# A change to a kernel

A Trainium2 kernel in raw Bass. Each change is traced through the code before it is run; then its result is given, and at the end why.

## The inputs

From the reference program:

~~~python
D_MODEL = 2048
BATCH = 1
SEQ = 512
DEPTH = 1
CTX_LEN = 256
GRID_W = 64
N_DIR = 2
D_MIX = D_MODEL
SSD_WIDTH = D_MIX // 2
GDN_WIDTH = D_MIX - SSD_WIDTH
SSD_HEAD_DIM = 64
SSD_HEADS = SSD_WIDTH // SSD_HEAD_DIM
SSD_GROUPS = 2
SSD_HEADS_PER_GROUP = SSD_HEADS // SSD_GROUPS
SSD_STATE = 128
SSD_CONV_DIM = SSD_WIDTH + 2 * SSD_GROUPS * SSD_STATE
GDN_HEAD_DIM = 128
GDN_HEADS = GDN_WIDTH // GDN_HEAD_DIM
GDN_CONV_DIM = 3 * GDN_WIDTH
CONV_K = 5
CHUNK = 128
EPS = 1e-6
OFF_XBC = D_MIX
OFF_DT = OFF_XBC + SSD_CONV_DIM
OFF_QKV = OFF_DT + N_DIR * SSD_HEADS
OFF_BETA = OFF_QKV + GDN_CONV_DIM
OFF_ALPHA = OFF_BETA + N_DIR * GDN_HEADS
IN_DIM = OFF_ALPHA + N_DIR * GDN_HEADS
DEPTH_2 = 2
PLE_DIM = 256
N_EVEN = (DEPTH_2 + 1) // 2
N_ODD = DEPTH_2 // 2
CHUNK_2 = 64
CONV_W = 4
A_DK = 128
A_WIDTH = D_MODEL // 2
A_HEADS = A_WIDTH // A_DK
A_DV = A_WIDTH // A_HEADS
A_QK = A_HEADS * A_DK
B_WIDTH = D_MODEL // 2
B_BLOCK = 128
B_BLOCKS = B_WIDTH // B_BLOCK
LRU_C = 8.0
def setup_inputs(seed=0):
    out = dict(first_inputs(seed))
    for name, value in second_inputs(seed + 1).items():
        if name != "x":
            out[name + "_2"] = value
    return out
def setup_inputs(seed=0):
    import zlib
    import numpy as np
    out = dict(_drawn_inputs(seed))
    spreads = {}
    factors = {'ctx': 3.457,
     'c_ctx': 4.806,
     'b_ada': 4.068,
     'post_norm_w': 3.183,
     'conv_ssd_b': 6.318,
     'ssd_d': 4.496,
     'ssd_norm_w': 3.596,
     'gdn_norm_w': 6.105,
     'e_norm_2': 4.794,
     'a_lb_logits_2': 8.0,
     'a_norm_2': 8.0,
     'b_conv_b_2': 3.45,
     'b_b_r_2': 8.0,
     'b_b_i_2': 5.551,
     'o_norm_2': 6.565,
     'c_conv_b_2': 200.0,
     'c_b_i_2': 64.0,
     'c_norm_2': 30.631,
     'ple_norm_2': 39.088,
     'final_norm_2': 20.534}
    for name, (base, spread) in spreads.items():
        noise = np.random.default_rng([zlib.crc32(name.encode()), seed]).standard_normal(out[name].shape)
        drawn = base * np.exp(spread * noise) if base else spread * noise
        out[name] = jnp.asarray(drawn.astype(out[name].dtype))
    for name, factor in factors.items():
        out[name] = (out[name] * factor).astype(out[name].dtype)
    return out
~~~

## The kernel

This version passes the check below. Parts that the changes do not touch are left out, as marked.

~~~python
from contextlib import ExitStack
import numpy as np
import concourse.bass as bass
from concourse import mybir
F32 = mybir.dt.float32
F32R = mybir.dt.float32r
ALU = mybir.AluOpType
ACT = mybir.ActivationFunctionType
AX = mybir.AxisListType
EXP_LN = "natural_log_exp_and_others"
P = 128
D = 2048
KD = D // P
LAT = 512
CTX = 256
TOK = CTX + LAT
GRID_W = 64
EPS = 1e-6
CHUNKS = TOK // P
# ... lines 20 to 25 left out
        before = nc.snapshot_sems()
# ... lines 27 to 30 left out
def stay_busy(pe, bank, tile, count):
    for _ in range(count):
        pe.matmul(bank[:, 0:P], tile[:], tile[:], start=True, stop=True)
class Sig:
    def __init__(self, sem, per=1, base=0):
        self.sem, self.per, self.base = sem, per, base
    def value(self, it, n):
        return it * self.per + (self.base + n)
# ... lines 39 to 78 left out
    ident, ones, neg = consts["ident"], consts["ones"], consts["neg"]
    with ExitStack() as ctx:
        def sb(name, *shape):
            return ctx.enter_context(nc.sbuf_tensor("gdn_" + name, [P, *shape], F32))
# ... lines 83 to 85 left out
        bank = [ctx.enter_context(nc.psum_tensor(f"gdn_bank{i}", [P, 512], F32)) for i in range(8)]
# ... lines 87 to 126 left out
        z_loaded, stored = sem("z_loaded"), sem("stored")
        squared, sums, norm_ln, inv_norm, normed = sem("squared"), sem("sums"), sem("norm_ln"), sem("inv_norm"), sem("normed")
# ... lines 129 to 866 left out
GW = HPG * SSD_P
# ... lines 868 to 874 left out
ROWS = [
    [("b_ada", 48), ("pre_norm_w", 16), ("post_norm_w", 16), ("conv_ssd_b", 12), ("ssd_norm_w", 8), ("gdn_norm_w", 1)],
    [("conv_ssd_w", 60), ("c_conv_w_2", 64)],
    [("conv_gdn_w", 120)],
    [("e_norm_2", 16), ("o_norm_2", 16), ("final_norm_2", 16), ("ple_norm_2", 32), ("a_norm_2", 8), ("c_norm_2", 16),
     ("b_conv_b_2", 8), ("b_b_r_2", 8), ("b_b_i_2", 8)],
# ... lines 881 to 895 left out
def columns(cols, name, lo=0, n=None):
    for t, tile in enumerate(ROWS):
        at = 0
        for key, rows in tile:
# ... lines 900 to 904 left out
def opening_stage(nc, a, consts, cols, vec, x, x_inv, c_act, c_pad, u, tok, rows, sq, sum_sq, w_small, w_parts, h_dram, kept, raw, w, lead):
    GROUP = 4
    WIDE = GROUP * P
    TILES = TOK // P
    RING, ROWS_IN = len(w), 4
# ... lines 910 to 914 left out
    with ExitStack() as ctx:
        def sb(name, *shape, dt=F32):
            return ctx.enter_context(nc.sbuf_tensor("mod_" + name, [P, *shape], dt))
        def sem(name):
            return nc.alloc_semaphore("mod_" + name)
        ident, ones = consts["ident"], consts["ones"]
# ... lines 921 to 928 left out
        acc = [ctx.enter_context(nc.psum_tensor(f"mod_acc{i}", [P, WIDE], F32)) for i in range(2)]
# ... lines 930 to 934 left out
        c_loaded, c_set, w_in = sem("c_loaded"), sem("c_set"), [sem(f"w_in{i}") for i in range(RING)]
# ... lines 936 to 939 left out
        normed, hi_set, lo_set = sem("normed"), sem("hi_set"), sem("lo_set")
# ... lines 941 to 1137 left out
        def _(dve):
# ... lines 1139 to 1233 left out
            for g in range(1, len(GROUPS) // 2):
                columns_of(2 * g + 1)
                low(range(GROUP * g, GROUP * (g + 1)))
                if g + 1 < len(GROUPS) // 2:
                    columns_of(2 * g + 2)
                    first(range(GROUP * (g + 1), GROUP * (g + 2)))
# ... lines 1240 to 1251 stand in the diff
        self.loads, self.sums = 0, 0
    def place(self, n):
        return n // (KD // self.ROWS), n % (KD // self.ROWS) * self.ROWS
    def load(self, sp, upto):
        while self.loads < min(upto, self.pieces):
            n = self.loads
            m, k0 = self.place(n)
            if n >= 2:
                sp.wait_ge(self.summed, self.ROWS * (n - 1))
            at = 2 * D + m * self.WIDE
            sp.dma_start(self.w[n % 2][:], self.w_v[:, k0:k0 + self.ROWS, at:at + self.WIDE]).then_inc(self.w_in[n % 2], 16)
            self.loads += 1
# ... lines 1264 to 1277 left out
    def columns_of(self, pe, bank):
        pe.wait_ge(self.summed, self.ROWS * self.pieces)
        for b in range(KD):
            last = pe.matmul(bank[:, b:b + 1], self.acc[:, b * P // self.WIDE, b * P % self.WIDE:b * P % self.WIDE + P],
                             self.consts["ones"][:, 0:1], start=True, stop=True)
        last.then_inc(self.ready, 1)
# ... lines 1284 to 1288 left out
class FirstWeights:
    def __init__(self, nc, chunks, lows):
        self.chunks, self.lows, self.tiles = chunks, lows, None
        self.w_in = [nc.alloc_semaphore(f"first_w_in{r}") for r in range(len(chunks))]
        self.hi_set, self.lo_set = nc.alloc_semaphore("first_w_hi_set"), nc.alloc_semaphore("first_w_lo_set")
    def load(self, sp, r):
        sp.dma_start(self.tiles[0][r][:], self.chunks[r]).then_inc(self.w_in[r], 16)
    def split_high(self, act):
        for r in range(len(self.chunks)):
            act.wait_ge(self.w_in[r], 16)
            act.activation(self.tiles[1][r][:], self.tiles[0][r][:], ACT.Copy).then_inc(self.hi_set, 1)
    def split_low(self, dve):
        dve.sem_inc(self.lo_set, len(self.chunks))
        for r in range(self.lows):
# ... lines 1303 to 1308 stand in the diff
        self.w, self.col0, self.blocks, self.kind, self.dst = w, col0, blocks, kind, dst
        self.func, self.taps, self.bias, self.extra = func, taps, bias, extra
        self.rounds = blocks // 4
# ... lines 1312 to 1319 stand in the diff
    KC = kd // C
    R = C
# ... lines 1322 to 1325 left out
    with ExitStack() as ctx:
        def sb(nm, *shape, dt=F32):
            return ctx.enter_context(nc.sbuf_tensor(f"{name}_{nm}", [P, *shape], dt))
        def sem(nm):
            return nc.alloc_semaphore(f"{name}_{nm}")
        tokens = lat0 + LAT
# ... lines 1332 to 1339 stand in the diff
        w_in, hi_s, lo_s = lead.w_in, lead.hi_set, lead.lo_set
        done_s, evac_s = sem("chunk_done"), sem("evacuated")
        tap_s, out_s = sem("taps"), sem("out_set")
        stored_s = [sem("stored0"), sem("stored1")]
# ... lines 1344 to 1346 left out
        plan, blocks_done, taps_done, outs_done, stores_done = [], 0, 0, 0, 0
# ... lines 1348 to 1384 left out
        def _(sp):
            def body(g, pl, it, final):
                w_v = g.w.rearrange("(k p) n -> p k n", p=P)
                for j in range(2 * C):
# ... lines 1389 to 1391 left out
                    sp.wait_ge(lo_s, pl["lo"].value(it, j + 1 - R))
                    sp.dma_start(w[j % R][:], w_v[:, c * KC:(c + 1) * KC, bass.ds(it * (2 * PAIR) + (g.col0 + q * PAIR), PAIR)]
                                 ).then_inc(w_in[j % R], 16)
                    if gate is not None and j == C:
                        if g is segments[0] and it == 0:
# ... lines 1397 to 1402 stand in the diff
                for j in range(2 * C):
                    q, c = j // C, j % C
# ... lines 1405 to 1410 stand in the diff
                    for kk in range(KC):
                        k = c * KC + kk
                        first, end = k == 0, k == kd - 1
# ... lines 1414 to 1421 left out
                        for i in range(2):
# ... lines 1423 to 1426 left out
                            if g.context[q]:
                                context = acc[q][i][1][:, 0:lat0]
                                pe.matmul(context, wh, c_hi[:, k, :], start=first, stop=False)
                                pe.matmul(context, wh, c_lo[:, k, :], start=False, stop=False)
                                pe.matmul(context, wl, c_hi[:, k, :], start=False, stop=end)
# ... lines 1432 to 1441 stand in the diff
                b, blk = s % 2, it * 4 + s
                if g.kind in ("conv5", "conv4"):
                    act.wait_ge(out_s, pl["out"].value(it, s + 1))
                elif g.kind in ("act", "sig2", "tok"):
                    act.wait_ge(evac_s, pl["evac"].value(it, s + 1))
# ... lines 1447 to 1459 left out
                else:
                    act.dma_start(g.dst[blk], out_b[b][:, 0, lat0:tokens]).then_inc(stored_s[b], 16)
            def body(g, pl, it, final):
                for q in range(2):
                    for c in range(C if not (final and q == 1) else 0):
                        j = (q + 1) * C + c
                        r = j % R
# ... lines 1467 to 1473 stand in the diff
                                act.activation(raw[b][:, 0:lat0], acc[q][b][1][:, 0:lat0], ACT.Copy)
                            act.activation(raw[b][:, lat0:tokens], acc[q][b][0][:, :], ACT.Copy).then_inc(evac_s, 1)
                    for b in range(2):
# ... lines 1477 to 1497 left out
                        elif g.kind == "keep":
                            act.activation(g.dst[:, bass.ds(blk, 1), :].rearrange("p o t -> p (o t)"), bank[:, :],
                                           ACT.Copy).then_inc(evac_s, 1)
                        elif g.kind == "gate":
                            act.wait_ge(out_s, pl["out"].value(it, s - 1) + 2)
# ... lines 1503 to 1510 stand in the diff
            dve.sem_inc(stored_s[0], 16)
            dve.sem_inc(stored_s[1], 16)
            if any(g.kind == "gate" for g in segments):
                dve.sem_inc(out_s, 2)
# ... lines 1515 to 1517 left out
            def taps(g, pl, it, s):
# ... lines 1519 to 1529 left out
                for j in (0, 1, 3, 4) if g.kind == "conv5" else (0, 1, 2):
# ... lines 1531 to 1546 left out
                    else:
                        dve.scalar_tensor_tensor(mixed[b][:, -off:LAT], raw[b][:, 0:LAT + off], weight(j),
                                                 mixed[b][:, -off:LAT], ALU.mult, ALU.add).then_inc(tap_s, 1)
                        n += 1
            def body(g, pl, it, final):
                for q in range(2):
                    for c in range(C if not (final and q == 1) else 0):
                        j = (q + 1) * C + c
# ... lines 1555 to 1560 stand in the diff
                        if g.kind in ("conv5", "conv4"):
                            taps(g, pl, it, s)
                            if gate is not None and s % 2 == 1:
                                gate.sum(dve, gate_pieces(g, it) - (1 if s == 1 else 0))
# ... lines 1565 to 1585 left out
        def _(pool):
            for c in range(C if x_in_dram else 0):
                if c >= 2:
                    pool.wait_ge(x_lo_set, c - 1)
# ... lines 1590 to 1595 stand in the diff
        self.kind, self.w, self.col, self.dst = kind, w, col, dst
        self.k_rows, self.kd = k_rows, kd
        self.acc, self.rows_set = acc, rows_set
        self.func, self.taps, self.bias, self.free, self.acc_free = func, taps, bias, free, acc_free
        self.width = {"tok": 2 * P, "wide": 4 * P}.get(kind, P)
        self.banks_free = banks_free
        self.finishes = kind in ("act", "conv4", "sig2")
        self.stores = stores
class Lead:
    def __init__(self, nc, name, chunks):
        self.chunks = chunks
        self.first, self.rest = range(len(chunks) - 1), range(len(chunks) - 1, len(chunks))
        self.w_in = [nc.alloc_semaphore(f"{name}_w_in{r}") for r in range(len(chunks))]
        self.hi_set, self.lo_set = nc.alloc_semaphore(f"{name}_hi_set"), nc.alloc_semaphore(f"{name}_lo_set")
    def place(self, slots, total):
        ring = len(slots[0])
        last = sorted((total - 1 - (total - 1 - r) % ring, r) for r in range(len(self.chunks)))
        self.last_use = [m for m, _ in last]
        self.w, self.w_hi, self.w_lo = ([tiles[r] for _, r in last] for tiles in slots)
    def load(self, sp, lo_set):
        for j, (w, k0, rows, col, width) in enumerate(self.chunks):
            sp.wait_ge(lo_set, self.last_use[j] + 1)
            sp.dma_start(self.w[j][:].rearrange("p (k n) -> p k n", k=rows),
                         w.rearrange("(k p) n -> p k n", p=P)[:, k0:k0 + rows, col:col + width]).then_inc(self.w_in[j], 16)
    def split_high(self, act, chunk_done, chunks):
        for j in chunks:
            act.wait_ge(self.w_in[j], 16)
            act.wait_ge(chunk_done, self.last_use[j] + 1)
            act.activation(self.w_hi[j][:], self.w[j][:], ACT.Copy).then_inc(self.hi_set, 1)
    def split_low(self, dve, chunks):
        for j in chunks:
            dve.wait_ge(self.hi_set, j + 1)
            dve.tensor_tensor(self.w_lo[j][:], self.w[j][:], self.w_hi[j][:].bitcast(F32), ALU.subtract).then_inc(self.lo_set, 1)
class Projection:
    CHUNK = 4 * P
    def __init__(self, nc, ctx, name, x, jobs, ring, inv, inv_col=None, acc=None, abreast=(), slots=None, lead=None, ahead=None):
        self.ahead = ahead or 2 * ring
        self.x_hi, self.x_lo = x
        self.jobs, self.ring, self.inv, self.inv_col = jobs, ring, inv, inv_col
        def sem(nm):
            return nc.alloc_semaphore(f"{name}_{nm}")
        def sb(nm, dt):
            return [ctx.enter_context(nc.sbuf_tensor(f"{name}_{nm}{r}", [P, self.CHUNK], dt)) for r in range(ring)]
        if lead is not None:
            slots = lead.w, lead.w_hi, lead.w_lo
        self.w, self.w_hi, self.w_lo = slots or (sb("w", F32), sb("w_hi", F32R), sb("w_lo", F32R))
        self.total = sum(job.kd for job in jobs)
        self.acc = acc or [[ctx.enter_context(nc.psum_tensor(f"{name}_acc{q}{i}", [P, 512], F32)) for i in range(2)] for q in range(2)]
        self.finish_no, self.store_no = [], []
        stored, finished = [0, 0], 0
# ... lines 1646 to 1662 left out
        self.chunks, self.chunk_of, self.job_end, self.chunk_end = [], {}, {}, {}
# ... lines 1664 to 1673 left out
            self.w_in, self.hi_set, self.lo_set = [sem(f"w_in{r}") for r in range(ring)], sem("hi_set"), sem("lo_set")
        self.x_set, self.evacuated, self.tapped = sem("x_set"), sem("evacuated"), sem("tapped")
        self.finished, self.stored = sem("finished"), [sem("stored0"), sem("stored1")]
# ... lines 1677 to 1705 left out
    def load_weights(self, sp, upto):
        while self.loads < min(upto, len(self.chunks)):
            m = self.loads
            job, k0, rows = self.chunks[m]
            if m >= self.ring:
                sp.wait_ge(self.lo_set, m - self.ring + 1)
            k0 = k0 if job.k_rows is None else job.k_rows[k0 // rows]
            src = job.w.rearrange("(k p) n -> p k n", p=P)[:, k0:k0 + rows, job.col:job.col + job.width]
            sp.dma_start(self.w[m % self.ring][:].rearrange("p (k n) -> p k n", k=rows), src
                         ).then_inc(self.w_in[m % self.ring], 16)
            self.loads += 1
# ... lines 1717 to 1790 left out
    def split_high(self, act, upto):
        while self.his < min(upto, len(self.chunks)):
            m = self.his
            act.wait_ge(self.w_in[m % self.ring], 16 * (m // self.ring + 1))
            if m >= self.ring:
                act.wait_ge(self.chunk_done, m - self.ring + 1)
            act.activation(self.w_hi[m % self.ring][:], self.w[m % self.ring][:], ACT.Copy).then_inc(self.hi_set, 1)
            self.his += 1
    def split_low(self, eng, upto):
        while self.los < min(upto, len(self.chunks)):
            m = self.los
            eng.wait_ge(self.hi_set, m + 1)
            eng.tensor_tensor(self.w_lo[m % self.ring][:], self.w[m % self.ring][:], self.w_hi[m % self.ring][:].bitcast(F32),
                              ALU.subtract).then_inc(self.lo_set, 1)
            self.los += 1
# ... lines 1806 to 1831 left out
        acc = self.accumulator(n)
# ... lines 1833 to 1875 left out
        self.a, self.raw, self.gdn_tabs, self.ssd_tabs, self.cum_rows, self.consts = a, raw, gdn_tabs, ssd_tabs, cum_rows, consts
        NS, NG = self.NS, self.NG = 2 * SSD_H, 2 * GDN_H
        N = self.N = NS + NG
        def sb(name, *shape):
            return ctx.enter_context(nc.sbuf_tensor("fg_" + name, [P, *shape], F32))
# ... lines 1881 to 1891 left out
        self.done = 0
    def load(self, sp):
        a, NS, N = self.a, self.NS, self.N
        for dst, ssd, gdn in ((self.bias, "ssd_dt_bias", "gdn_dt_bias"), (self.rate, "ssd_a_log", "gdn_a_log")):
            sp.dma_start(dst[:, 0:NS], a[ssd].rearrange("l d h -> l (d h)").to_broadcast([P, NS])).then_inc(self.loaded, 16)
            sp.dma_start(dst[:, NS:N], a[gdn].rearrange("l d h -> l (d h)").to_broadcast([P, self.NG])).then_inc(self.loaded, 16)
# ... lines 1898 to 1908 left out
        NS, NG, N, raw, x, soft, log_a, beta = self.NS, self.NG, self.N, self.raw, self.x, self.soft, self.log_a, self.beta
# ... lines 1910 to 1971 left out
class SsdSlots:
    LAST = 20
    def __init__(self, total):
        order, self.before = [], {}
        def put(item, steps):
            order.append(item)
# ... lines 1978 to 1985 stand in the diff
            for i in range(ADDS):
                put(("add", g, i), 4)
# ... lines 1988 to 2000 left out
            self.at[item] = passed
# ... lines 2002 to 2009 stand in the diff
    ident, ones, neg = consts["ident"], consts["ones"], consts["neg"]
    with ExitStack() as ctx:
        def sb(name, *shape):
            return ctx.enter_context(nc.sbuf_tensor("ssd_" + name, [P, *shape], F32))
        def sem(name):
            return nc.alloc_semaphore("ssd_" + name)
# ... lines 2016 to 2021 left out
        bank = [ctx.enter_context(nc.psum_tensor(f"ssd_bank{i}", [P, 512], F32)) for i in range(8)]
# ... lines 2023 to 2025 left out
            halves = early.enter_context(nc.sbuf_tensor("ssd_halves", [P, SSD_G, LC, 2, 2, HPG], F32))
# ... lines 2027 to 2030 left out
        stored, z_stored = sem("stored"), sem("z_stored")
        jobs = []
        for g in range(SSD_G):
            for b in range(GB):
# ... lines 2035 to 2041 stand in the diff
        xw_set, add_ready, h_decayed, h_set, xdt_set = sem("xw_set"), sem("add_ready"), sem("h_decayed"), sem("h_set"), sem("xdt_set")
# ... lines 2043 to 2045 left out
        sums, inv_ln, inv_set, normed = sem("sums"), sem("inv_ln"), sem("inv_set"), sem("normed")
        z_set, z_out_set = sem("z_set"), sem("z_out_set")
        hi_set, halves_set, halves_turned, split_set = sem("hi_set"), sem("halves_set"), sem("halves_turned"), sem("split_set")
# ... lines 2049 to 2056 left out
        def _(sp):
            def load(g):
                if g > 0:
                    sp.wait_ge(y_gated, LC * g)
                sp.dma_start(x_in[:], xbcT[g * GB:(g + 1) * GB].rearrange("b p t -> p b t")).then_inc(loaded, 16)
                sp.dma_start(b_in[:], xbcT[g + 8]).then_inc(loaded, 16)
                sp.dma_start(c_in[:], xbcT[g + 10, :, CTX:TOK]).then_inc(loaded, 16)
            def store(g):
                for b in range(GB):
                    sp.wait_ge(normed, GB * g + b + 1)
                    sp.dma_start(yT[g * GB + b], y[:, b, :]).then_inc(stored, 16)
            def store_z(g, blocks=range(GB)):
                for b in blocks:
                    sp.wait_ge(z_out_set, GB * g + b + 1)
                    sp.dma_start(zT[SSD_H // 2 + g * GB + b], z_out[:, b, :]).then_inc(z_stored, 16)
# ... lines 2072 to 2081 stand in the diff
            proj.sp_upto(sp, slots.at[("y", 0, 2 * LC - 1)])
            load(1)
# ... lines 2084 to 2098 left out
        def _(pe):
            def expo_sums(g, n):
                N = MASKS * g + n
# ... lines 2102 to 2112 left out
            def outputs(g, pr):
# ... lines 2114 to 2121 left out
                for r in range(4 * half, 4 * half + 4):
                    out = bank[2 + c % 2][(r % 2) * SSD_P:(r % 2 + 1) * SSD_P, (r // 2) * P:(r // 2 + 1) * P]
                    cols = slice(r * SSD_P, (r + 1) * SSD_P)
                    for d in range(2):
                        j = ORDER[d].index(c + CTX_CHUNKS)
                        at = (2 * pr + d) % 4
# ... lines 2128 to 2134 stand in the diff
            gates.pe_rows(pe)
            pe.wait_ge(halves_set, 2 * SSD_G)
# ... lines 2137 to 2195 left out
        def _(act):
            def silu_out(g, blocks=range(GB)):
# ... lines 2198 to 2207 stand in the diff
            for g in range(SSD_G):
                for r in range(TURNS):
# ... lines 2210 to 2226 left out
                def growth(n):
                    N = MASKS * g + n
# ... lines 2229 to 2259 left out
        def _(pool):
            pool.wait_ge(gates.dve_n, 15)
            for g in range(SSD_G):
# ... lines 2263 to 2279 left out
                for n in range(MASKS):
# ... lines 2281 to 2286 left out
                    if n == 0 and g > 0:
                        pool.wait_ge(sums, g)
                    pool.tensor_tensor(c_grow[:, n % 4, :, :], grow[:, n % 2, :, :], c_in[:, c * P:(c + 1) * P].unsqueeze(1)
                                       .to_broadcast([P, 4, P]), ALU.mult).then_inc(cgrow_set, 1)
# ... lines 2291 to 2300 stand in the diff
            cum = tabs[:, 3, CTX_CHUNKS:CHUNKS]
            dve.tensor_copy(cum_hi[:], cum).then_inc(hi_set, 1)
            turns = ident[:].rearrange("p (c l n) -> p c l n", c=LC, l=2)
            dve.tensor_tensor(pick[:].rearrange("p c d r -> p c (d r)"), turns[:, :, 0, :], turns[:, :, 1, :], ALU.add).then_inc(hi_set, 1)
            dve.wait_ge(hi_set, 2)
            for g in range(SSD_G):
                hs = slice(g * HPG, (g + 1) * HPG)
                dve.tensor_copy(halves[:, g, :, 0], cum_hi[:, :, :, hs].bitcast(F32)).then_inc(halves_set, 1)
                dve.tensor_tensor(halves[:, g, :, 1], cum[:, :, :, hs], cum_hi[:, :, :, hs].bitcast(F32), ALU.subtract).then_inc(halves_set, 1)
            dve.wait_ge(skip_in, 16)
# ... lines 2311 to 2379 left out
    def __init__(self, nc, name, ones, h, sum_sq, gain, proj, inv, eps, bank):
        self.ones, self.h, self.sum_sq, self.gain, self.proj, self.inv, self.eps, self.bank = ones, h, sum_sq, gain, proj, inv, eps, bank
        def sem(nm):
            return nc.alloc_semaphore(f"{name}_{nm}")
        self.hi_set, self.eps_set = sem("u_hi_set"), sem("eps_set")
        self.sums_ready, self.ln_set, self.inv_set = sem("sums_ready"), sem("ln_set"), sem("inv_set")
    def act(self, act):
        proj = self.proj
# ... lines 2388 to 2396 left out
        proj = self.proj
# ... lines 2398 to 2415 left out
        self.ones, self.h, self.h_dram, self.y_dram, self.post_gain, self.gain = ones, h, h_dram, y_dram, post_gain, gain
        self.proj, self.lead, self.y_ring, self.mixed, self.sq, self.total = proj, lead, y_ring, mixed, sq, total
        self.inv, self.eps, self.bank = inv, eps, bank
# ... lines 2419 to 2430 left out
        proj = self.proj
# ... lines 2432 to 2455 left out
        proj = self.proj
# ... lines 2457 to 2472 left out
        proj.act_jobs = self.lead
# ... lines 2474 to 2493 left out
        proj = self.proj
# ... lines 2495 to 2518 left out
        proj.dve_jobs = self.lead
# ... lines 2520 to 2596 left out
    ident, ones, scan_masks, start = consts["ident"], consts["ones"], consts["scan"], consts["start"]
    w = a["e_w_in_2"].rearrange("l k n -> (l k) n")
    gain, norm_w, lower = columns(cols, "e_norm_2"), columns(cols, "a_norm_2"), vec["lower"]
# ... lines 2600 to 2602 left out
    plan = EvenSlots()
    with ExitStack() as ctx:
        def sb(name, *shape, dt=F32):
            return ctx.enter_context(nc.sbuf_tensor("ev_" + name, [P, *shape], dt))
# ... lines 2607 to 2622 left out
        raw, mixed = ([sb(f"{nm}{b}", LAT) for b in range(2)] for nm in ("raw", "mixed"))
# ... lines 2624 to 2635 left out
        jobs = []
# ... lines 2637 to 2658 left out
        proj = Projection(nc, ctx, "ev", (u_hi, u_lo), jobs, 8, inv, inv_col, acc=[second[0:2], second[2:4]],
                          abreast=(plan.LEAD, plan.LEAD + 1, plan.LEAD + 2), slots=slots)
        following.place(slots, len(proj.chunks))
        tail.place()
        proj.raw, proj.mixed = raw, mixed
# ... lines 2664 to 2680 left out
        stored, l_stored = sem("stored"), sem("l_stored")
# ... lines 2682 to 3064 left out
    ident, ones, neg, start, last_row = (consts[n] for n in ("ident", "ones", "neg", "start", "last"))
    w = a["o_w_in_2"].rearrange("l k n -> (l k) n")
    gain, norm_w = columns(cols, "o_norm_2"), columns(cols, "c_norm_2")
# ... lines 3068 to 3074 left out
        def sb(name, *shape, dt=F32, owner=ctx):
            return owner.enter_context(nc.sbuf_tensor("od_" + name, [P, *shape], dt))
# ... lines 3077 to 3084 left out
        tabs = sb("tabs", ML_TABS, ML_CH, ML_H)
# ... lines 3086 to 3145 left out
            def load(hd):
                b = hd % 2
                sp.dma_start(k_in[b][:], qk_dram[hd + ML_H]).then_inc(loaded[b], 16)
                sp.dma_start(q_in[b][:], qk_dram[hd]).then_inc(loaded[b], 16)
                sp.dma_start(v_tok[b][:], v_view[:, :, ML_E * P * hd:ML_E * P * (hd + 1)]).then_inc(loaded[b], 16)
# ... lines 3151 to 3412 left out
    def __init__(self, kind, at, w, col):
        self.kind, self.at, self.w, self.col = kind, at, w, col
        self.kd, self.width = (2, 2 * P) if kind == "embed" else (KD, P)
        self.chunks = self.kd * self.width // Projection.CHUNK
# ... lines 3417 to 3434 left out
        def sb(name, *shape, dt=F32):
            return owner.enter_context(nc.sbuf_tensor(f"ta{i}_{name}", [P, *shape], dt))
# ... lines 3437 to 3471 left out
    def load_weights(self, sp, lo, hi):
        for m in range(lo, min(hi, len(self.chunk_job))):
            job = self.jobs[self.chunk_job[m]]
            rows = Projection.CHUNK // job.width
            k0 = (m - self.first_chunk[self.chunk_job[m]]) * rows
            if m >= self.RING:
                sp.wait_ge(self.lo_set, m - self.RING + 1)
            sp.dma_start(self.w[m % self.RING][:].rearrange("p (k n) -> p k n", k=rows),
                         job.w.rearrange("(k p) n -> p k n", p=P)[:, k0:k0 + rows, job.col:job.col + job.width]
                         ).then_inc(self.w_in[m % self.RING], 16)
# ... lines 3482 to 3588 left out
        def split_high(upto):
            while done[0] < min(upto, len(self.chunk_job)):
                m = done[0]
                act.wait_ge(self.w_in[m % RING], 16 * (m // RING + 1))
                if m >= RING:
                    act.wait_ge(chunk_done, m - RING + 1)
                act.activation(self.w_hi[m % RING][:], self.w[m % RING][:], ACT.Copy).then_inc(self.hi_set, 1)
                done[0] += 1
# ... lines 3597 to 3683 left out
        def split_low(upto):
            while done[0] < min(upto, len(self.chunk_job)):
                m = done[0]
                dve.wait_ge(self.hi_set, m + 1)
                dve.tensor_tensor(self.w_lo[m % RING][:], self.w[m % RING][:], self.w_hi[m % RING][:].bitcast(F32), ALU.subtract
                                  ).then_inc(self.lo_set, 1)
                done[0] += 1
# ... lines 3691 to 3745 left out
def kernel_program(nc, a, out):
# ... lines 3747 to 3752 left out
    with ExitStack() as ctx:
        def sb(name, *shape):
            return ctx.enter_context(nc.sbuf_tensor(name, [P, *shape], F32))
# ... lines 3756 to 3763 left out
        def split_pair(owner, name, *shape):
            return [owner.enter_context(nc.sbuf_tensor(f"{name}_{part}", [P, *shape], F32R)) for part in ("hi", "lo")]
# ... lines 3766 to 3769 left out
        def overlay(name, *shape):
            return laid.enter_context(nc.sbuf_tensor(name, [P, *shape], F32))
        with ExitStack() as first:
            for key in FIRST_CONSTS:
                consts[key] = first.enter_context(nc.sbuf_tensor("k_" + key, [P, *CONSTS[key]], F32))
            gdn_tabs = first.enter_context(nc.sbuf_tensor("gdn_tabs", [P, GDN_TABS, CHUNKS, 2, GDN_H], F32))
            with ExitStack() as laid:
                c_pad = overlay("c_pad", KD, B32)
            ssd_tabs = first.enter_context(nc.sbuf_tensor("ssd_tabs", [P, SSD_TABS, CHUNKS, 2, SSD_H], F32))
            with ExitStack() as laid:
# ... lines 3780 to 3785 stand in the diff
                        return owner.enter_context(nc.sbuf_tensor(f"{name}_{part}", [P, KD, n], F32R))
                    with nc.sbuf_tensor("x1", [P, KD, LAT], F32, side="right") as x_lat, \
                            nc.sbuf_tensor("x1_inv", [P, TOK], F32, side="right") as x_inv:
                        c_act = gates.enter_context(nc.sbuf_tensor("c_act", [P, KD, 2], F32))
# ... lines 3790 to 3807 left out
                        pieces = pieces[3:] + pieces[:3]
                        first_w = FirstWeights(nc, [w_in.rearrange("(k p) n -> p k n", p=P)[:, 4 * r:4 * r + 4, OFF_QKV:OFF_QKV + 2 * P]
                                                    for r in range(4)], 2)
                        with ExitStack() as laid:
                            first_w.tiles = [[laid.enter_context(nc.sbuf_tensor(f"p1_{nm}{r}", [P, 4, 2 * P], dt)) for r in range(4)]
                                             for nm, dt in (("w", F32), ("w_hi", F32R), ("w_lo", F32R))]
                        laid_w = inner.enter_context(nc.sbuf_tensor("p1_space", [P, 5 * 16 * P], F32))
                        kept = nc.alloc_semaphore("x_kept")
# ... lines 3816 to 3836 stand in the diff
                      a["w_out"].rearrange("l k n -> (l k) n"), y1[0:MIX], mix_part, kq_tile)
        for key in LATE_CONSTS:
            consts[key] = sb("k_" + key, *CONSTS[key])
        h = sb("h", KD, LAT)
        p_tok, p_in = sb("p_tok", LAT // P, 2 * P), nc.alloc_semaphore("p_in")
        slots = [[ctx.enter_context(nc.sbuf_tensor(f"{nm}{r}", [P, Projection.CHUNK], dt)) for r in range(6)]
# ... lines 3843 to 3853 left out
        def first_tail(owner):
            owner.enter_context(nc.sbuf_tensor("sum_sq_pad", [P, LAT], F32))
# ... lines 3856 to 3888 left out
~~~

## The check

Each version is built for the chip and then run in the instruction-level simulator with its race detector on. The run must end, and the outputs must be finite and agree with the reference within bounds. A version can fail by a data race, a semaphore race, a deadlock, NaN or inf, wrong values, a read of memory that it has not written, or a refusal by the build. The simulator fills memory that was never written with NaN and refuses most reads of bytes that still belong to an earlier tile.

## Change 1, to the kernel above

~~~diff
--- before.py
+++ after.py
@@ -1240,12 +1240,12 @@
             lead.split_low(dve)
 class GateStream:
     ROWS, WIDE = 4, 512
-    def __init__(self, nc, ctx, a, consts, cols, c_act, post_gain):
+    def __init__(self, nc, ctx, a, consts, cols, c_act, post_gain, w):
         self.consts, self.cols, self.c_act, self.post_gain = consts, cols, c_act, post_gain
         self.w_v = a["w_ada"].rearrange("l (p k) n -> (l p) k n", k=KD)
         self.groups = D // self.WIDE
         self.pieces = self.groups * KD // self.ROWS
-        self.w = [ctx.enter_context(nc.sbuf_tensor(f"gate_w{i}", [P, self.ROWS, self.WIDE], F32)) for i in range(2)]
+        self.w = w
         self.acc = ctx.enter_context(nc.sbuf_tensor("gate_acc", [P, self.groups, self.WIDE], F32))
         self.w_in = [nc.alloc_semaphore(f"gate_w_in{i}") for i in range(2)]
         self.summed, self.ready, self.biased = (nc.alloc_semaphore("gate_" + n) for n in ("summed", "ready", "biased"))
@@ -1303,6 +1303,26 @@
             dve.wait_ge(self.hi_set, r + 1)
             dve.tensor_tensor(self.tiles[2][r][:], self.tiles[0][r][:], self.tiles[1][r][:].bitcast(F32), ALU.subtract
                               ).then_inc(self.lo_set, 1)
+class ZLead:
+    RING = 4
+    def __init__(self, nc, owner, w):
+        self.source = w.rearrange("(k p) n -> p k n", p=P)
+        self.chunks = list(range(self.RING))
+        self.w, self.w_hi, self.w_lo = ([owner.enter_context(nc.sbuf_tensor(f"z_{nm}{r}", [P, Projection.CHUNK], dt, side="right"))
+                                         for r in self.chunks] for nm, dt in (("w", F32), ("w_hi", F32R), ("w_lo", F32R)))
+        self.w_in = [nc.alloc_semaphore(f"z_w_in{r}") for r in self.chunks]
+        self.hi_set, self.lo_set = nc.alloc_semaphore("z_hi_set"), nc.alloc_semaphore("z_lo_set")
+    def load(self, sp):
+        for r in self.chunks:
+            sp.dma_start(self.w[r][:].rearrange("p (k n) -> p k n", k=4), self.source[:, 4 * r:4 * r + 4, 0:P]).then_inc(self.w_in[r], 16)
+    def split_high(self, act):
+        for r in self.chunks:
+            act.wait_ge(self.w_in[r], 16)
+            act.activation(self.w_hi[r][:], self.w[r][:], ACT.Copy).then_inc(self.hi_set, 1)
+    def split_low(self, dve):
+        for r in self.chunks:
+            dve.wait_ge(self.hi_set, r + 1)
+            dve.tensor_tensor(self.w_lo[r][:], self.w[r][:], self.w_hi[r][:].bitcast(F32), ALU.subtract).then_inc(self.lo_set, 1)
 class Segment:
     def __init__(self, w, col0, blocks, kind, dst, func=None, taps=None, bias=None, extra=None, context=(True, True)):
         self.context = context if kind == "conv5" else (False, False)
@@ -1312,8 +1332,8 @@
         main = {"conv4": 4, "gate": 2}.get(kind, 0)
         per_block = [(9 if self.context[s // 2] else 5) if kind == "conv5" else main for s in range(4)]
         self.taps_before = [sum(per_block[:s]) for s in range(5)]
-@stage
-def project_stage(nc, name, x, segments, lat0=0, kd=KD, x_from=None, reload=None, context=None, gate=None, lead=None, kept=None):
+def project_stage(nc, name, x, segments, lat0=0, kd=KD, x_from=None, reload=None, context=None, gate=None, lead=None, kept=None,
+                  conv_tiles=None, following=None):
     has_ctx = lat0 > 0
     has_conv = any(s.kind in ("conv5", "conv4") for s in segments)
     C = min(4, kd)
@@ -1332,8 +1352,7 @@
         w, w_hi, w_lo = lead.tiles
         early = lead.lows
         out_b = [sb(f"out{b}", 2 if any(s.kind == "sig2" for s in segments) else 1, tokens) for b in range(2)]
-        raw = [sb(f"raw{b}", tokens) for b in range(2)] if has_conv else None
-        mixed = [sb(f"mixed{b}", tokens) for b in range(2)] if has_conv else None
+        raw, mixed = conv_tiles
         banks = 2 if has_ctx or any(s.kind == "tok" for s in segments) else 1
         acc = [[[ctx.enter_context(nc.psum_tensor(f"{name}_acc{q}{i}{r}", [P, 512], F32)) for r in range(banks)]
                 for i in range(2)] for q in range(2)]
@@ -1397,6 +1416,8 @@
                             sp.wait_ge(kept, 16)
                         gate.load(sp, gate_pieces(g, it))
             rounds(sp, body)
+            sp.wait_ge(gate.summed, gate.ROWS * gate.pieces)
+            following.load(sp)
         @block.tensor
         def _(pe):
             def body(g, pl, it, final):
@@ -1405,6 +1426,9 @@
                     if c == 0:
                         pe.wait_ge(evac_s, pl["evac"].value(it, 2 * q - 2))
                     pe.wait_ge(lo_s, pl["lo"].value(it, j + 1))
+                    if final and q == 1 and c == C - 1:
+                        pe.wait_ge(evac_s, plan[-1]["evac"].value(segments[-1].rounds - 1, 2))
+                        gate.columns_of(pe, acc[0][0][1])
                     if x_from is not None and g is segments[0] and q == 0:
                         pe.wait_ge(x_lo_set, c + 1)
                     hi, lo = w_hi[j % R], w_lo[j % R]
@@ -1432,10 +1456,6 @@
                             last = pe.matmul(lat, wl, x_hi[:, k, :], start=False, stop=end)
                     last.then_inc(done_s, 1)
             rounds(pe, body)
-            if gate is not None:
-                pe.wait_ge(evac_s, plan[-1]["evac"].value(segments[-1].rounds - 1, 2))
-                gate.columns_of(pe, acc[0][0][1])
-                stay_busy(pe, acc[0][1][1], gate.consts["ones"], 27)
         @block.scalar
         def _(act):
             def store(g, pl, it, s):
@@ -1467,7 +1487,11 @@
                         act.wait_ge(w_in[r], pl["loads"][r].value(it, 16 * (j // R + 1)))
                         act.wait_ge(done_s, pl["done"].value(it, j + 1 - R))
                         act.activation(w_hi[r][:], w[r][:], ACT.Copy).then_inc(hi_s, 1)
+                    if final and q == 1:
+                        following.split_high(act)
                     act.wait_ge(done_s, pl["done"].value(it, (q + 1) * C))
+                    if g is segments[0] and it == 0 and q == 0:
+                        act.wait_ge(kept, 16)
                     if g.kind in ("conv5", "conv4"):
                         for b in range(2):
                             if g.context[q]:
@@ -1503,8 +1527,6 @@
                             act.activation(out_b[b][:, 0, :], bank[:, :], ACT.Sigmoid).then_inc(evac_s, 1)
                         store(g, pl, it, s)
             rounds(act, body)
-            for b in range(2):
-                act.wait_ge(stored_s[b], stores_done + 16)
         @block.vector
         def _(dve):
             dve.sem_inc(evac_s, 4)
@@ -1555,6 +1577,8 @@
                         r = j % R
                         dve.wait_ge(hi_s, pl["hi"].value(it, j + 1))
                         dve.tensor_tensor(w_lo[r][:], w[r][:], w_hi[r][:].bitcast(F32), ALU.subtract).then_inc(lo_s, 1)
+                    if final and q == 1:
+                        following.split_low(dve)
                     for b in range(2):
                         s = 2 * q + b
                         here = bass.ds(it * 4 + s, 1)
@@ -1590,6 +1614,8 @@
                 pool.dma_start(x_ring[:, c % 2], x_from[c * KC:(c + 1) * KC].rearrange("b p t -> p b t")).then_inc(x_in[c % 2], 16)
             if reload is not None:
                 pool.dma_start(reload[0][:], reload[1].rearrange("b p t -> p b t")).then_inc(reloaded, 16)
+        return dict(done=(done_s, blocks_done // 2 * C), evacuated=(evac_s, blocks_done + 4),
+                    stored=[(stored_s[b], stores_done + 16) for b in range(2)])
 class Job:
     def __init__(self, kind, w, col, dst=None, func=None, taps=None, bias=None, free=None, stores=False, acc_free=None,
                  acc=None, rows_set=None, k_rows=None, kd=KD, banks_free=()):
@@ -1978,8 +2004,8 @@
             self.before[item] = steps
         for g in range(SSD_G):
             if g == 0:
-                put("sums", 10)
-                put("rows", 14)
+                put("sums", 16)
+                put("rows", 12)
             put(("first", g), 4 if g == 0 else 8)
             for r in range(TURNS):
                 put(("turn", g, r), 2 - g)
@@ -2002,8 +2028,7 @@
 TURNS = CHUNKS + 2
 ADDS = 2 * (CHUNKS - 1)
 MASKS = 4 * LC
-@stage
-def ssd_stage(nc, a, consts, u, w_z, raw, cum_split, gdn_tabs, tabs, cum_rows, xbcT, norm_w, zT, yT, kq_tile, kq, kq_in, qkvT):
+def ssd_stage(nc, a, consts, u, w_z, raw, cum_split, gdn_tabs, tabs, cum_rows, xbcT, norm_w, zT, yT, kq_tile, kq, kq_in, qkvT, made, lead):
     ORDER = [list(range(CHUNKS)), [1, 0, 5, 4, 3, 2]]
     EXPO_BANK = [0, 1, 5, 6]
     RING = 4
@@ -2035,7 +2060,9 @@
                 jobs.append(Job("plain", w_z, (g * GB + b) * P, y[:, b, :], free=(stored, 16 * GB * g) if g else None))
             for b in range(GB):
                 jobs.append(Job("plain", w_z, (SSD_H // 2 + g * GB + b) * P, z_out[:, b, :], free=(z_stored, 16 * GB * g) if g else None))
-        proj = Projection(nc, ctx, "z", u, jobs, RING, None, acc=[[bank[4]], [bank[7]]])
+        jobs[1].acc_free = made["evacuated"]
+        proj = Projection(nc, ctx, "z", u, jobs, RING, None, acc=[[bank[7]], [bank[4]]], lead=lead)
+        proj.x_waited = KD
         slots = SsdSlots(KD * len(jobs))
         loaded, skip_in, skip_set, consts_set = sem("loaded"), sem("skip_in"), sem("skip_set"), sem("consts_set")
         turned, copied, cb_ready, cb_set = sem("turned"), sem("copied"), sem("cb_ready"), sem("cb_set")
@@ -2072,10 +2099,12 @@
             def load_kq(hd):
                 sp.dma_start(kq[hd][:, 0:LAT], qkvT[hd, :, CTX:TOK]).then_inc(kq_in[hd], 16)
                 sp.dma_start(kq[hd][:, LAT:LAT + TOK], qkvT[hd + GDN_H]).then_inc(kq_in[hd], 16)
-            proj.load_weights(sp, 2)
+            proj.load_weights(sp, 2 * RING)
+            sp.wait_ge(*made["done"])
             gates.load(sp)
-            proj.load_weights(sp, RING)
             sp.dma_start(row[:], a["ssd_d"].to_broadcast([P, SSD_H])).then_inc(skip_in, 16)
+            for b in range(2):
+                sp.wait_ge(*made["stored"][b])
             load(0)
             proj.sp_upto(sp, slots.at["rows"])
             gates.store(sp)
@@ -2128,7 +2157,6 @@
                         pe.matmul(out, x_dt[:, c % 2, d, cols], dec[:, at, r % 4, :], start=(d == 0), stop=False)
                         last = pe.matmul(out, h_state[:, d, slot(j - 1), cols], c_grow[:, at, r % 4, :], start=False, stop=(d == 1))
                 last.then_inc(y_mms, 1)
-            stay_busy(pe, bank[0], ones, 14)
             proj.pe_upto(pe, slots.at["sums"])
             gates.pe_sums(pe)
             proj.pe_upto(pe, slots.at["rows"])
@@ -2198,10 +2226,10 @@
                 for b in blocks:
                     act.wait_ge(proj.evacuated, 2 * GB * g + GB + b + 1)
                     act.activation(z_out[:, b, :], z_out[:, b, :], ACT.Silu).then_inc(z_out_set, 1)
+            proj.split_high(act, RING + 1)
             act.preload_act_table_set(EXP_LN)
-            proj.split_high(act, 2)
             gates.act_logs(act)
-            proj.split_high(act, RING)
+            proj.split_high(act, RING + 3)
             gates.act_tables(act)
             proj.act_upto(act, slots.at["rows"])
             act.wait_ge(consts_set, 1)
@@ -2291,10 +2319,9 @@
         @block.vector
         def _(dve):
             dve.memset(eps[:], EPS).then_inc(consts_set, 1)
-            dve.sem_inc(proj.x_set, KD)
-            proj.split_low(dve, 2)
+            proj.split_low(dve, RING + 1)
             gates.dve_logs(dve)
-            proj.split_low(dve, RING)
+            proj.split_low(dve, RING + 3)
             gates.dve_tables(dve)
             proj.dve_upto(dve, slots.at["sums"])
             dve.tensor_scalar(ncum[:], tabs[:, 3], -1.0, None, ALU.mult).then_inc(skip_set, 1)
@@ -3780,6 +3807,7 @@
                 cum_split = [laid.enter_context(nc.sbuf_tensor("ssd_cum_split", [P, SSD_G, P], F32R)),
                              laid.enter_context(nc.sbuf_tensor("ssd_pick", [P, LC, 2, HPG], F32R))]
             with ExitStack() as gates:
+                z_space = first.enter_context(ExitStack())
                 raw_gates = gates.enter_context(nc.sbuf_tensor("raw_gates", [P, CHUNKS, GATES], F32))
                 with ExitStack() as inner:
                     def half(owner, name, part, n):
@@ -3816,21 +3844,33 @@
                         opening_stage(nc, a, consts, cols, vec, (x_ctx, x_lat), x_inv, c_act, c_pad, (u_ctx, u), tok, rows, sq, sum_sq, w_small,
                                       [w_in[:, OFF_DT:OFF_QKV], w_in[:, OFF_BETA:OFF_BETA + 4 * GDN_H]], h_dram, kept, raw_gates, pieces, first_w)
                     inner.enter_context(nc.sbuf_tensor("p1_space_lo", [P, 8 * 2 * P], F32))
+                    with ExitStack() as laid:
+                        conv_tiles = [[laid.enter_context(nc.sbuf_tensor(f"p1_{nm}{b}", [P, TOK], F32, side="right")) for b in range(2)]
+                                      for nm in ("raw", "mixed")]
+                    kq_tile = first.enter_context(nc.sbuf_tensor("kq", [P, CHUNKS * GW], F32, side="right"))
+                    kq = [kq_tile[:, n * (LAT + TOK):min((n + 1) * (LAT + TOK), CHUNKS * GW)] for n in range(3)]
+                    kq_in = [nc.alloc_semaphore(f"kq_in{i}") for i in range(2)]
+                    with ExitStack() as laid:
+                        gate_w = [laid.enter_context(nc.sbuf_tensor(f"gate_w{b}", [P, GateStream.ROWS, GateStream.WIDE], F32, side="right"))
+                                  for b in range(2)]
+                    joined = nc.snapshot_sems()
+                    z_lead = ZLead(nc, z_space, w_in)
                     gdn_taps, ssd_taps = columns(cols, "conv_gdn_w"), columns(cols, "conv_ssd_w")
                     ssd_bias = columns(cols, "conv_ssd_b")
-                    project_stage(nc, "p1", u, [
+                    made = project_stage(nc, "p1", u, [
                         Segment(w_in, OFF_QKV, GDN_H, "conv5", qkv, ACT.Silu, gdn_taps, None, QKV_BLOCKS, (False, False)),
                         Segment(w_in, OFF_QKV + GDN_H * P, 2 * GDN_H, "conv5", qkv[GDN_H:], ACT.Silu, gdn_taps[:, GDN_H:], None,
                                 QKV_BLOCKS),
                         Segment(w_in, OFF_XBC, 8, "conv5", xbc, ACT.Silu, ssd_taps, ssd_bias, XBC_BLOCKS),
                         Segment(w_in, OFF_XBC + 8 * P, 4, "conv5", xbc[8:], ACT.Silu, ssd_taps[:, 8:], ssd_bias[:, 8:], XBC_BLOCKS,
                                 (True, False)),
-                    ], lat0=CTX, context=u_ctx, gate=(a, consts, cols, c_act, vec["post_gain"]), lead=first_w, kept=kept)
-                kq_tile = first.enter_context(nc.sbuf_tensor("kq", [P, CHUNKS * GW], F32, side="right"))
-                kq = [kq_tile[:, n * (LAT + TOK):min((n + 1) * (LAT + TOK), CHUNKS * GW)] for n in range(3)]
-                kq_in = [nc.alloc_semaphore(f"kq_in{i}") for i in range(2)]
+                    ], lat0=CTX, context=u_ctx, gate=(a, consts, cols, c_act, vec["post_gain"], gate_w), lead=first_w, kept=kept, conv_tiles=conv_tiles,
+                        following=z_lead)
                 ssd_stage(nc, a, consts, u, w_in, raw_gates, cum_split, gdn_tabs, ssd_tabs, cum_rows, xbc, columns(cols, "ssd_norm_w"), z1, y1[0:8],
-                          kq_tile, kq, kq_in, qkv)
+                          kq_tile, kq, kq_in, qkv, made, z_lead)
+                z_space.close()
+                nc.clear_and_free_semaphores(nc.allocated_since(joined))
+                nc.all_engine_barrier()
             mix_part = scratch("mix_part", KD, P, LAT)
             gdn_stage(nc, consts, kq, kq_in, qkv, gdn_tabs, cum_rows, columns(cols, "gdn_norm_w"), z1[8:16], y1[8:16],
                       scratch("blocks_in", 2, 2, 2, CHUNKS, 4, B32, B32), scratch("blocks_out", 2, 2, 2, 2, CHUNKS, 4, B32, B32),
~~~

### Trace

1. Diff by hunk.
 - GateStream receives `w` instead of allocating two 8 KiB tiles.
 - New `ZLead`: four chunks, twelve 2 KiB tiles on the right side, semaphores `z_w_in*`, `z_hi_set`, `z_lo_set`.
 - `project_stage` loses `@stage`, takes `conv_tiles` and `following`.
 - SP tail waits `gate.summed`, then loads z chunks. PE calls `gate.columns_of` before the last chunk; `stay_busy` is dropped. ACT splits z highs in the final q=1, waits `kept` in round 0, and drops its final `stored_s` waits. DVE splits z lows. The stage returns `made`.
 - `SsdSlots`: sums 10→16, rows 14→12 (positions 16 and 28).
 - `ssd_stage` loses `@stage`; acc order becomes bank 7, bank 4; `lead=lead`, `x_waited = KD`; split counts change to 5 and 7; SP waits on `made`.
 - Caller: right-side overlays, `joined`, then close, clear and barrier.

2. Right-side bytes. `conv_tiles` is 4 × 768 × 4 = 12288 B. `kq` is 6 × 512 × 4 = 12288 B, the same range exactly. `gate_w` covers the next 16 KiB. z `w` (8 KiB) lies over gate_w0, z `w_hi` over gate_w1, z `w_lo` in the 8 KiB beyond. The right side reaches 36 KiB, against 28 KiB of raw, mixed and gate tiles formerly left plus no kq. Growth in the project stage is about 8 KiB; the left total cannot be formed from the printed lines. In the ssd stage 24 KiB of ring merely changes side.

3. Does anything hit x1 (32 KiB, right) while its store is in flight? SP has `sp.wait_ge(kept, 16)` before the first gate load. ACT has `act.wait_ge(kept, 16)` at `g is segments[0] and it == 0 and q == 0`, before the first write of `raw`. DVE writes `mixed` only from `raw`, so it follows. z `w_lo` comes far later, behind the same chain. Both waits precede the first touches.

4. z loads over gate_w. SP: `sp.wait_ge(gate.summed, gate.ROWS * gate.pieces)`: groups 4, pieces 4·16/4 = 16, so 64. All DVE reads of both gate tiles are then complete. `w_hi` is written by ACT after `w_in[r]`, itself after that wait. The overlay holds.

5. Can the early `columns_of` deadlock? PE now needs summed 64 before (q=1, c=3) of the last round, while DVE blocks 2 and 3 need that chunk. Sums must finish by s==1 of the last round. Rounds: 2+4+2+1 = 9. `gate_pieces` is left out. The ring of two and the `- (1 if s == 1 else 0)` fit two pieces a round: round 0 sums to 1, then 2; round 4 to 9, 10; round 7 to 15, 16. Sixteen is then reached before round 8. A formula that keeps the last piece for s==3 of round 8 would hang; the printed lines point to the former without proving it. ACT waiting z `w_in` and DVE waiting z `hi_set` in the final q=1 rest on the same 64 and on SP being through its own rounds. SP's final weight waits need lo splits, which precede `following.split_low`.

6. `columns_of` writes acc[0][0][1], bank 1. The wait on evac `(rounds-1, 2)` covers both q=0 blocks of the last round, whose context was in banks 1 and 3. The q=1 matmuls do not touch bank 1. Each column is a single start/stop matmul, so cleared bits lose nothing, per the Trainium skill's PSUM page: bits clear, data stay.

7. PSUM across the join. Project order over q,i,r puts q=1 in banks 4 to 7: lat 4 and 6, context 5 and 7. ssd job 0 writes bank 7. Its last use is segment 3's q=1 context; PE waited evac `value(it, 2q-2)` with q=1 before the final half, which covers every earlier round given `dve.sem_inc(evac_s, 4)`. Bank 7 is unused in the final q=1. Job 1 writes bank 4, read by ACT at the very end: `jobs[1].acc_free = made["evacuated"]`, 36+4 = 40. That is the full count.

8. What of `gates.pe_sums`, which now comes at step 16, before job 1's acc_free wait? Its bank is left out. It consumes results of the gate logs, which ACT and DVE produce after finishing their project programs, so evacuation and the gate's bank 1 read lie before it.

9. Chunk counts. Job 0 is chunks 0–3, exactly the lead. SP `load_weights(sp, 8)`: m=4 waits lo_set 1, m=7 waits lo_set 4. ACT to 5: m=4 waits w_in[0] ≥ 32 and chunk_done 1; PE reaches that with lead lows only. ACT to 7: m=6 waits chunk_done 3, met by PE inside its first 16 steps, before pe_sums. PE to 28 needs chunks 4, 5, 6, hence lo_set 7; DVE splits 7. Position rows moved 24→28, one whole chunk, so each lookahead moves with chunk_done. No cycle forms. That `Projection` starts its counters at `len(lead.chunks)` is in left-out lines; `ZLead` supplies chunks, w, w_hi, w_lo, w_in, hi_set and lo_set.

10. `x_set` increments are removed together with `proj.x_waited = KD`; u was set before the project stage, behind a barrier. Pairing holds.

11. SP at the join: `sp.wait_ge(*made["done"])` is 36//2·4 = 72 increments of `done_s`, one per chunk, with no seed. After that u_ctx and the p1 weights are no longer read by PE. Then gate loads and `row`. Before `load(0)` come both stored waits, with the same `stores_done + 16` ACT used. `load(0)` reads xbc in DRAM, so it needs exactly these; kq loads later follow them too, so qkv and conv tile reads are settled.

12. Left-side reuse without the ACT stored wait. Is something written by ACT or DVE over `out_b` while the last stores read it? Below `out_b` in the project stage lie u_ctx hi and lo (32 KiB, if in inner), p1_space (40 KiB) and p1_space_lo (8 KiB). Early ssd writes are eps, gate tiles, `row`, and y block 0 when job 0 is evacuated. These are small unless preceded by large tiles. The ssd allocation order is left out, so an overlap is not shown. This is the weakest place.

13. DVE `memset(eps)` comes after DVE's last taps, which need raw of the last half, hence done 72. PE reads are over by then. Fits.

14. Semaphores: `kq_in` is allocated before `joined`, so it survives the clear. z, p1, gate and ssd semaphores come after and are cleared once. `kept` is older and only waited on. `z_space.close()` frees the top of the right stack. Whether the clear needs a barrier ahead of it is in the left-out stage wrapper and Block exit.

15. The EXP_LN preload moves behind Copy splits. The Trainium skill's ScalarE page says copy is in every set, so any active set serves.

16. Weighing: bank reuse, overlay order and counts all close. The riskiest new access is ACT and DVE writing ssd tiles while project stores still read `out_b`; load(0) is closed by `sp.wait_ge(*made["stored"][b])`, the rest hangs on unseen layout. Next is the early `columns_of`, dependent on `gate_pieces`. The forecast is a pass, with a data race as the main alternative.

Verdict before the run: it passes the check (chance of passing: 69 in 100).

### Result

The version failed with a data race.

~~~text
RaceCondition: Single-core race (core 0)
WRITE(ssd_halves) without proper synchronization with prior op READ(p1_out0) that updates p1_stored0 to 304, but this WRITE only waited on p1_stored0 >= 288 since its last clear or decrement (96 increments before that are not counted). The prior op is SDMA packets on HWDGE queue of Activation (qActDynamicHW) engines 0,1,2,3,4,5,6,7,8,9,10,11,12,13,14,15 (#40 on engine 0).
Prior Instruction I-4813 : ACT DMACopy wait:S[p1_out_set]>=35 out=[dt.float32@s_xbc_set+983296:[[768, 128], [1, 512]]] in=[dt.float32@p1_out0_set+256:[[768, 128], [1, 512]]] queue=qActDynamicHW mode=Copy oob_is_err=True cce_op=AluOpType.bypass single_packet=False ant_dge_precooked=True  update:S[p1_stored0]+=16
Current Instruction I-8123 : DVE TensorCopy out=[dt.float32@ssd_halves_set+128:[[256, 128], [32, 4], [1, 16]]] in=[dt.float32@ssd_cum_hi_set+8:[[128, 128], [16, 8], [1, 8]]]  update:S[ssd_halves_set]++1
~~~

## Trying a fix

Step 12 names it: `ssd_halves` lies over `p1_out0`, and DVE waited on `p1_stored0` only to 288, while ACT's last store brings 304, the count in `made["stored"]`. The removed ACT waits set it off; DVE, ACT and Pool each need both counts before later tiles.

~~~diff
--- before.py
+++ after.py
@@ -2232,4 +2232,6 @@
             proj.split_high(act, RING + 3)
             gates.act_tables(act)
+            for b in range(2):
+                act.wait_ge(*made["stored"][b])
             proj.act_upto(act, slots.at["rows"])
             act.wait_ge(consts_set, 1)
@@ -2287,4 +2289,6 @@
         @block.gpsimd
         def _(pool):
+            for b in range(2):
+                pool.wait_ge(*made["stored"][b])
             pool.wait_ge(gates.dve_n, 15)
             for g in range(SSD_G):
@@ -2324,4 +2328,6 @@
             proj.split_low(dve, RING + 3)
             gates.dve_tables(dve)
+            for b in range(2):
+                dve.wait_ge(*made["stored"][b])
             proj.dve_upto(dve, slots.at["sums"])
             dve.tensor_scalar(ncum[:], tabs[:, 3], -1.0, None, ALU.mult).then_inc(skip_set, 1)
~~~

DVE now holds the full 304 before both `halves` writes, and ACT and Pool hold it before their later tiles. The final stores depend only on project work that precedes these waits, so no cycle forms, and no space is added. The earlier gate table writes lie before the waits and drew no message. A second fault in the unseen layout, or at the semaphore clear after the stage, is the main remaining risk. Chance of passing: 72 in 100.

The patched version passed the check.

The pass confirms that the missing order was behind the final output stores; the DVE wait cures the reported write, though the patched version was not run on a chip. "DVE, ACT and Pool each need both counts" is unproven: the message shows only a DVE write against a read of `p1_out0`, so the wait on the second count and the ACT and Pool waits guess at unseen layout. They add order that the message does not ask for. "Step 12 names it" goes too far: step 12 asked about writes over `out_b` but did not name `ssd_halves`.

## Why change 1 failed

The deciding rule is the one on the Trainium skill's DMA page: only the full increment shows that a DMA has finished with its bytes. An engine may write over a freed SBUF tile that a DMA reads only when it knows that the DMA has finished with its bytes, as it does behind that DMA's full count. Before the change, ACT's closing `act.wait_ge(stored_s[b], stores_done + 16)` gave it, and the stage exit, whose lines are left out, must have carried it to the other engines.

On a chip, altered bytes could therefore be stored into `xbc` block 10. The long gap before the write makes that unlikely, but nothing forbids it (not run).

The trace in hindsight. The forecast of the trace was wrong. Step 12 asked the right question, then listed the early ssd writes as "eps, gate tiles, `row`, and y block 0" and missed `halves`. That tile is printed, owned by `early`, and its writes have only `dve.wait_ge(hi_set, 2)` just before them.

Step 12 set the risk aside because an overlap was not shown, and step 16 forecast a pass although no printed line ordered DVE after the stores. Walking DVE's waits back would have shown this: the `gates` loads and the weight chunks it needs leave SP before SP's `stored` waits, so they carry no order. The bodies of `gates.dve_logs`, `gates.dve_tables` and `proj.dve_upto` are left out, and the message shows that they bring none either.

Step 11 is right for SP's own later transfers, and the order it found does not extend to DVE's writes of `halves`. The other counts stand on recount: 64 sums, 72 chunks, 40 evacuations, and seven low splits for position 28.

To carry over. When a stage's final wait on its output stores is removed and its tiles are freed, check every engine of the next stage, not only the DMA queue that got the wait. Each write that may reuse those bytes needs a wait chain that shows the stores that read them complete, as one to their full count does.
